# First-stage modulation sums: how the two partial accumulators are combined, with the `mac0` counts that go with it

A Trainium2 kernel in raw Bass, reviewed for correctness before it was run.

## The reference

~~~python
import math
import jax
import jax.numpy as jnp
from jax import lax
import numpy as np
D_MODEL = 2048
BATCH = 1
SEQ = 512
DEPTH = 1
CHUNK = 64
D_RNN = D_MODEL
LRU_HEADS = 8
LRU_BLOCK = D_RNN // LRU_HEADS
LRU_C = 8.0
CONV_W = 4
D_POOL = D_MODEL // 2
POOL_WINDOWS = (2, 4, 8, 16)
POOL_GROUPS = len(POOL_WINDOWS)
POOL_GW = D_POOL // POOL_GROUPS
N_BRANCH = 2
D_IN = 2 * D_RNN + D_POOL + N_BRANCH * D_MODEL
D_FF = 5632
FFN_CONV_W = 3
N_ADA = 6
EPS = 1e-6
kernel_name = "hybrid_rglru_pool_streaming_trunk"
def rms_norm(x, g):
    xf = x.astype(jnp.float32)
    y = xf * lax.rsqrt(jnp.mean(xf * xf, axis=-1, keepdims=True) + EPS)
    return (y * g.astype(jnp.float32)).astype(x.dtype)
def causal_dwconv(x, w, b):
    k_w = w.shape[0]
    s = x.shape[1]
    xp = jnp.pad(x, ((0, 0), (k_w - 1, 0), (0, 0)))
    y = b
    for k in range(k_w):
        y = y + xp[:, k:k + s] * w[k]
    return y
def _lru_combine(left, right):
    a1, b1 = left
    a2, b2 = right
    return a1 * a2, a2 * b1 + b2
def rg_lru(x, wa, ba, wx, bx, lam):
    bsz, s, _ = x.shape
    xh = x.reshape(bsz, s, LRU_HEADS, LRU_BLOCK)
    r = jax.nn.sigmoid((jnp.einsum('bshi,hij->bshj', xh, wa).reshape(bsz, s, D_RNN) + ba).astype(jnp.float32))
    i = jax.nn.sigmoid((jnp.einsum('bshi,hij->bshj', xh, wx).reshape(bsz, s, D_RNN) + bx).astype(jnp.float32))
    log_a = LRU_C * r * jax.nn.log_sigmoid(lam.astype(jnp.float32))
    a = jnp.exp(log_a)
    inp = jnp.sqrt(-jnp.expm1(2.0 * log_a)) * (i * x.astype(jnp.float32))
    _, h = lax.associative_scan(_lru_combine, (a, inp), axis=1)
    return h.astype(x.dtype)
def multiscale_pool(x, w, b, scale):
    bsz, s, _ = x.shape
    xg = x.reshape(bsz, s, POOL_GROUPS, POOL_GW).astype(jnp.float32)
    pos = jnp.arange(s, dtype=jnp.float32)
    pooled = []
    for g, win in enumerate(POOL_WINDOWS):
        xi = xg[:, :, g]
        cs0 = jnp.pad(jnp.cumsum(xi, axis=1), ((0, 0), (1, 0), (0, 0)))
        upper = cs0[:, 1:]
        lower = jnp.pad(cs0[:, :s + 1 - win], ((0, 0), (win - 1, 0), (0, 0)))
        count = jnp.minimum(pos + 1.0, float(win))[None, :, None]
        pooled.append((upper - lower) / count - xi)
    p = jnp.stack(pooled, axis=2).astype(x.dtype)
    y = jnp.einsum('bsgc,gcd->bsgd', p, w).reshape(bsz, s, D_POOL) + b
    return y * scale
def setup_inputs(seed: int = 0) -> dict:
    key = jax.random.key(seed)
    ks = jax.random.split(key, 32)
    L, D = DEPTH, D_MODEL
    f32 = jnp.float32
    def nrm(k, shape, fan_in, mult=1.0):
        return jax.random.normal(k, shape, f32) * (mult * fan_in ** -0.5)
    def small(k, shape, s=0.02):
        return jax.random.normal(k, shape, f32) * s
    u = jax.random.uniform(ks[10], (L, D_RNN), f32, 0.9, 0.999)
    sig = u ** (1.0 / LRU_C)
    lam = jnp.log(sig) - jnp.log1p(-sig)
    return {
        "x": jax.random.normal(ks[0], (BATCH, SEQ, D), f32),
        "c": jax.random.normal(ks[1], (BATCH, D), f32),
        "ada_w": nrm(ks[2], (L, D, N_ADA * D), D, 0.5),
        "ada_b": small(ks[3], (L, N_ADA * D)),
        "norm_mix_g": 1.0 + small(ks[4], (L, D)),
        "w_in": nrm(ks[5], (L, D, D_IN), D),
        "b_in": small(ks[6], (L, D_IN)),
        "conv_w": nrm(ks[7], (L, CONV_W, D_RNN), CONV_W),
        "conv_b": small(ks[8], (L, D_RNN)),
        "lru_wa": nrm(ks[9], (L, LRU_HEADS, LRU_BLOCK, LRU_BLOCK), LRU_BLOCK),
        "lru_ba": small(ks[11], (L, D_RNN)),
        "lru_wx": nrm(ks[12], (L, LRU_HEADS, LRU_BLOCK, LRU_BLOCK), LRU_BLOCK),
        "lru_bx": small(ks[13], (L, D_RNN)),
        "lru_lambda": lam,
        "pool_w": nrm(ks[14], (L, POOL_GROUPS, POOL_GW, POOL_GW), POOL_GW),
        "pool_b": small(ks[15], (L, D_POOL)),
        "pool_scale": 1.0 + small(ks[16], (L, D_POOL), 0.1),
        "proj_a": nrm(ks[17], (L, D_RNN, D), D_RNN),
        "proj_b": nrm(ks[18], (L, D_POOL, D), D_POOL),
        "w_out": nrm(ks[19], (L, D, D), D),
        "norm_ffn_g": 1.0 + small(ks[20], (L, D)),
        "w_up": nrm(ks[21], (L, D, 2 * D_FF), D),
        "ffn_conv_w": nrm(ks[22], (L, FFN_CONV_W, 2 * D_FF), FFN_CONV_W),
        "ffn_conv_b": small(ks[23], (L, 2 * D_FF)),
        "w_down": nrm(ks[24], (L, D_FF, D), D_FF),
        "final_g": 1.0 + small(ks[25], (D,)),
    }
def reference(x, c, ada_w, ada_b, norm_mix_g, w_in, b_in, conv_w, conv_b,
              lru_wa, lru_ba, lru_wx, lru_bx, lru_lambda, pool_w, pool_b,
              pool_scale, proj_a, proj_b, w_out, norm_ffn_g, w_up, ffn_conv_w,
              ffn_conv_b, w_down, final_g):
    c_act = jax.nn.silu(c)
    for l in range(DEPTH):
        mod = c_act @ ada_w[l] + ada_b[l]
        sh1, sc1, gt1, sh2, sc2, gt2 = [m[:, None, :] for m in jnp.split(mod, N_ADA, axis=-1)]
        h = rms_norm(x, norm_mix_g[l]) * (1.0 + sc1) + sh1
        z = h @ w_in[l] + b_in[l]
        x_rnn, g_rnn, x_pool, g_br = jnp.split(
            z, [D_RNN, 2 * D_RNN, 2 * D_RNN + D_POOL], axis=-1)
        xr = causal_dwconv(x_rnn, conv_w[l], conv_b[l])
        ya = rg_lru(xr, lru_wa[l], lru_ba[l], lru_wx[l], lru_bx[l], lru_lambda[l])
        ya = ya * jax.nn.gelu(g_rnn)
        yb = multiscale_pool(x_pool, pool_w[l], pool_b[l], pool_scale[l])
        gate_a, gate_b = jnp.split(jax.nn.sigmoid(g_br), N_BRANCH, axis=-1)
        merged = gate_a * (ya @ proj_a[l]) + gate_b * (yb @ proj_b[l])
        x = x + gt1 * (merged @ w_out[l])
        h = rms_norm(x, norm_ffn_g[l]) * (1.0 + sc2) + sh2
        up = causal_dwconv(h @ w_up[l], ffn_conv_w[l], ffn_conv_b[l])
        u_act, u_lin = jnp.split(up, 2, axis=-1)
        x = x + gt2 * ((jax.nn.silu(u_act) * u_lin) @ w_down[l])
    return rms_norm(x, final_g)
_drawn_inputs = setup_inputs
def setup_inputs(seed=0):
    import zlib
    import numpy as np
    out = dict(_drawn_inputs(seed))
    spreads = {}
    factors = {'norm_mix_g': 8.0,
     'b_in': 4.934,
     'conv_b': 4.944,
     'lru_wa': 2.674,
     'lru_ba': 45.294,
     'lru_bx': 21.689,
     'pool_b': 22.136,
     'pool_scale': 3.803,
     'norm_ffn_g': 8.0,
     'ffn_conv_b': 8.0,
     'final_g': 2.718}
    for name, (base, spread) in spreads.items():
        noise = np.random.default_rng([zlib.crc32(name.encode()), seed]).standard_normal(out[name].shape)
        drawn = base * np.exp(spread * noise) if base else spread * noise
        out[name] = jnp.asarray(drawn.astype(out[name].dtype))
    for name, factor in factors.items():
        out[name] = (out[name] * factor).astype(out[name].dtype)
    return out
~~~

## The kernel before

This version passed the check below.

Parts that the change does not touch are left out, as marked.

~~~python
import concourse.bass as bass
from concourse import mybir
from contextlib import ExitStack
F32 = mybir.dt.float32
F32R = mybir.dt.float32r
ALU = mybir.AluOpType
ACT = mybir.ActivationFunctionType
P = 128
KB = 1024
QT = 4
UC = 256
EPS = 1e-6
LRU_C = 8.0
WINDOWS = (2, 4, 8, 16)
PAD = 16
RAW, SPLIT = 4, 2
STAGE0 = 7
CHUNK = 2
STAGE = 4
MC = 512
class Steps:
    def __init__(self, sem):
# ... lines 23 to 34 left out
def trunk_kernel(nc, x, c, ada_w, ada_b, norm_mix_g, w_in, b_in, conv_w, conv_b, lru_wa, lru_ba, lru_wx,
                 lru_bx, lru_lambda, pool_w, pool_b, pool_scale, proj_a, proj_b, w_out, norm_ffn_g, w_up,
                 ffn_conv_w, ffn_conv_b, w_down, final_g, out):
    S, D = x.shape[1], x.shape[2]
    NT = D // P
    ST = S // P
    NQ = NT // QT
    DF = w_down.shape[1]
    GROUPS = DF // P // QT
    HEADS = lru_wa.shape[1]
    TAPS = conv_w.shape[1]
    PAIRS = NT // 2
    PT = pool_b.shape[1] // P
    GT, XP, GA, GB = NT, 2 * NT, 2 * NT + PT, 3 * NT + PT
# ... lines 49 to 51 left out
    U_PW = U_GB0 + NQ
    U_GB1 = U_PW + 2
    U_B = U_GB1 + NQ
    B_SEG = 6
    B_TURNS = 3
    EARLY = 2
    R_BLOCK = EARLY + 2 * B_TURNS
    U_B2 = U_B + 2 * B_SEG * B_TURNS
    U_R = U_B2 + 4
    R_SEG = 9
    R_HEADS = 4
    R_TURNS = HEADS // R_HEADS
    U_M = U_R + R_SEG * HEADS
    U_O = U_M + 8 * PAIRS
    U_F = U_O + 4 * PAIRS
    U_L = U_F + 16
    F_SEG = 24
    U_D = U_L + F_SEG * (GROUPS - 1)
    UNITS = U_D + 8
    TWO = R_TURNS
# ... lines 72 to 80 left out
    resid_spill = nc.dram_tensor("resid_spill", (P, NT, S), F32, kind="Internal").ap()
    pool_spill = nc.dram_tensor("pool_spill", (P, NT, S), F32, kind="Internal").ap()
    def by_tile(v):
        return v.rearrange("a (t p) -> (a t) p", p=P)
    FT = 2 * DF // P
    packs = [[("c", c), ("g_mix", norm_mix_g), ("ada_b", ada_b)],
# ... lines 87 to 91 left out
    NP = len(packs)
    place, pack_rows, param_loads = {}, [], []
    for n, pack in enumerate(packs):
        at = 0
        for name, v in pack:
            count = v.shape[0] * v.shape[1] // P
            place[name] = n * P + at
            param_loads.append((n, at, count, by_tile(v)))
            at += count
        assert at <= P
        pack_rows.append(at)
    ctx = ExitStack()
    with ctx:
        def sem(name):
            return ctx.enter_context(nc.semaphore(name))
        base = -(-nc.sbuf_base // 64) * 64
        top = [0]
        def at(name, shape, dt, offset):
# ... lines 110 to 112 left out
            top[0] = max(top[0], offset + size)
            return nc.alloc_sbuf_tensor_at(name, shape, dt, offset=base + offset)
        TILE = 4 * S
        PAIR = 2 * TILE
# ... lines 117 to 125 left out
        xn = at("xn", [P, NT, S], F32, B)
        ada_stage0 = at("ada_stage0", [P, STAGE0, CHUNK, MC], F32, B2)
        ada_acc0 = at("ada_acc0", [P, 2, MC], F32, B2 + STAGE0 * 4 * KB)
        yb_hi = at("yb_hi", [P, PT, S], F32R, B)
        yb_lo = at("yb_lo", [P, PT, S], F32R, B + 16 * KB)
# ... lines 131 to 160 left out
        W = Z1 + 7 * PAIR
        UNIT = 4 * QT * UC
# ... lines 163 to 165 left out
        K = W + (RAW + 2 * SPLIT) * UNIT
# ... lines 167 to 169 left out
        ident = at("ident", [P, P], F32, K2)
        ones = at("ones", [P, P], F32, K2 + 512)
        K3 = K2 + 1024
        names = ["cact", "gain1", "gain2", "lam_abs", "lam_neg", "sig_l", "ser_s", "ser_s2", "ser_p", "rate", "neg_rate"]
# ... lines 174 to 180 left out
        rstd_wide = at("rstd_wide", [P, ST, P], F32, K4 + 4 * MC)
        ada_acc1 = at("ada_acc1", [P, 2, MC], F32, K4 + 8 * MC)
        gate_a = at("gate_a", [P, 2, S], F32, K4 + 4 * MC)
        pb_in = at("pb_in", [P, 2, S], F32, K4 + 4 * MC + PAIR)
        assert base + top[0] <= nc.sbuf_usable_end, (base + top[0], nc.sbuf_usable_end)
        ps = ctx.enter_context(nc.psum_tensor("ps", [P, 8, S], F32))
        def col(name, t, n=1):
            if isinstance(t, int):
                return par[:, place[name] + t:place[name] + t + n]
            return par[:, bass.ds(t + place[name], n)]
        def cols(tensor, t, n=1):
            return tensor[:, t:t + n] if isinstance(t, int) else tensor[:, bass.ds(t, n)]
        SH1, SC1, GT1, SH2, SC2, GT2 = (k * NT for k in range(6))
        w_loaded = [sem(f"w_loaded{k}") for k in range(RAW)]
# ... lines 195 to 202 left out
        x_turned, xT_ready, xn_ready = sem("x_turned"), sem("xT_ready"), sem("xn_ready")
        mac0, shared0, reduced0, mod0_ready = sem("mac0"), sem("shared0"), sem("reduced0"), sem("mod0_ready")
        h_ready, h_hi, h_lo = sem("h_ready"), sem("h_hi"), sem("h_lo")
        spilled = sem("spilled")
        z_ready, pool_f, pool_hi_ready, pool_lo_ready = sem("z_ready"), sem("pool_f"), sem("pool_hi_ready"), sem("pool_lo_ready")
        yb_f, yb_hi_ready, yb_lo_ready = sem("yb_f"), sem("yb_hi_ready"), sem("yb_lo_ready")
        gate_ready, pb_made = sem("gate_ready"), sem("pb_made")
        mac, reduced, mod_ready = sem("mac"), sem("reduced"), sem("mod_ready")
        rate_in, lam_sig, rate_ready = sem("rate_in"), sem("lam_sig"), sem("rate_ready")
        r_ready, tanh_ready = sem("r_ready"), sem("tanh_ready")
        xr_ready, xr_hi_ready, xr_lo_ready = sem("xr_ready"), sem("xr_hi_ready"), sem("xr_lo_ready")
        gates_ready, decay_ready, decay_sq = sem("gates_ready"), sem("decay_ready"), sem("decay_sq")
        var_ready, root_ready, gelu_ready = sem("var_ready"), sem("root_ready"), sem("gelu_ready")
        ya_f, ya_hi_ready, ya_lo_ready = sem("ya_f"), sem("ya_hi_ready"), sem("ya_lo_ready")
        pb_back, merged_ready, mg_hi, mg_lo = sem("pb_back"), sem("merged_ready"), sem("mg_hi"), sem("mg_lo")
        resid_in = [sem(f"resid_in{q}") for q in range(NQ)]
        x2_ready, sq_ready, sq_used = sem("x2_ready"), sem("sq_ready"), sem("sq_used")
        sum2, var2, std2, xn2_ready, h2_ready = sem("sum2"), sem("var2"), sem("std2"), sem("xn2_ready"), sem("h2_ready")
        h2_hi, h2_lo = sem("h2_hi"), sem("h2_lo")
        tap_ready, conv_ready, silu_ready = sem("tap_ready"), sem("conv_ready"), sem("silu_ready")
        uf_ready, u_hi_ready, u_lo_ready, down_added = sem("uf_ready"), sem("u_hi_ready"), sem("u_lo_ready"), sem("down_added")
        scaled_ready, turned, rows_ready = sem("scaled_ready"), sem("turned"), sem("rows_ready")
        sum3, var3, std3, rstd3 = sem("sum3"), sem("var3"), sem("std3"), sem("rstd3")
        rows_act, rows_dve, out_stored = sem("rows_act"), sem("rows_dve"), sem("out_stored")
        steps_v = sem("steps_v")
        first_blocks = [b for q in range(NQ) for b in (SC1 // QT + q, SH1 // QT + q)]
        LATER = GT1 // QT
        CH = NT // CHUNK
        QC = 2 * CH
        SHARE = {b: () if b < 2 else ((0, 1), ())[b % 2] for b in range(2 * NQ)}
        def chunk_of(n):
            return n // CH, n % CH, n % CH in SHARE[n // CH]
        def summed(n):
            ours = sum(chunk_of(m)[2] for m in range(n + 1))
            return CHUNK * (n + 1 - ours) + (n + 1) // CH, ours
        X_BEFORE = {1: 0, 2: 1, 3: 2, 4: 3}
        UNIT_BEFORE = {11: 0, 12: 1, 18: 2, 20: 3}
        SPLIT_FIRST = 13
        SPLIT_AFTER = (9, 13, 17)
        split_due = {QC * (q + 1) + k: 3 * q + 2 + r for q in range(NQ - 1) for r, k in enumerate(SPLIT_AFTER)}
        h_lo_due = {QC * (q + 1) + 1: q for q in range(NQ - 1)}
        B_FEED = (0, 1, 2, 3)
        R_FEED = (0, 1, 2, 5)
        R_SUM = (1, 2, 4, 6)
        DVE_ROWS, ACT_ROWS = (0, 1), (2, 3)
        OUT_PARTS = (slice(0, D // 2), slice(D // 2, D - UC))
        MERGE_AT = {4: (0, 1), 5: (2, 3), 6: (4, 5)}
        EARLY_FEED = ((U_P3, U_P3 + 1, U_P3 + 3, U_GB0 + 1), (U_GB0 + 3, U_PW + 1, U_GB1, U_GB1 + 2))
        EARLY_SUM = ((U_P3 + 1, U_P3 + 2, U_GB0, U_GB0 + 2), (U_PW, U_GB1, U_GB1 + 1, U_GB1 + 3))
        LRU_UNITS = [U_R + R_SEG * k + 6 for k in range(R_HEADS)]
        assert sorted(u % RAW for u in LRU_UNITS) == list(range(RAW))
        def lru_extra(u):
            return sum(k % RAW == u % RAW and k <= u for k in LRU_UNITS), 1
        def win_of(p):
            return (win_a, win_b)[p % 2]
        def span(start, n):
            return slice(start, start + n) if isinstance(start, int) else bass.ds(start, n)
        block = ctx.enter_context(nc.Block())
        @block.sync
        def _(sp):
            def load(u, src, i=None, n=0, dst=None):
                if i is not None:
                    sp.wait_ge(lo_made, i * n + (u - RAW + 1))
                elif u >= RAW:
                    sp.wait_ge(lo_made, u - RAW + 1)
                sp.dma_start(w_raw[:, u % RAW] if dst is None else dst, src).then_inc(w_loaded[u % RAW], 16)
            def at_reg(v):
                return v if isinstance(v, int) else sp.snap(v)
            def win(tile, q):
                return win_v[:, q * QT:(q + 1) * QT, span(at_reg(tile * P), UC)]
            def ada0(n):
                blk, k = first_blocks[n // CH], n % CH
                if n >= STAGE0:
                    rows_done, shares_done = summed(n - STAGE0)
                    if chunk_of(n - STAGE0)[2]:
                        sp.wait_ge(shared0, shares_done)
                    else:
                        sp.wait_ge(mac0, rows_done)
                sp.dma_start(ada_stage0[:, n % STAGE0], ada_v[:, k * CHUNK:(k + 1) * CHUNK, blk * MC:(blk + 1) * MC]
                             ).then_inc(ada0_in[n % STAGE0], 16)
            def p_unit(u):
                return win(XP + 2 * (u % 3), u // 3) if u < U_P3 else win(XP + 6, u - U_P3)
            for n, a, count, v in param_loads:
                if n == 0:
                    sp.dma_start(pack_in[a:a + count, n], v).then_inc(pack0_in, 16)
            for n in range(QC * NQ):
                if n in X_BEFORE:
# ... lines 290 to 317 left out
            def proj_b_unit(j, k):
                return pb_v[:, k * QT:(k + 1) * QT, span(at_reg(j * UC), UC)]
            with sp.Fori(0, B_TURNS) as i:
                for half in range(2):
# ... lines 322 to 342 left out
            def out_unit(k, d):
                return wout_v[:, k * QT:(k + 1) * QT, span(at_reg(d * UC), UC)]
            for k in range(4):
                load(U_O + k, out_unit(k, 0))
# ... lines 347 to 356 left out
            def up(q, g, p):
                return wup_v[:, q * QT:(q + 1) * QT, span(at_reg(g * (QT * P) + ((p // 2) * UC + (p % 2) * DF)), UC)]
            def down(d, g):
                return wdn_v[:, span(at_reg(g * QT), QT), d * UC:(d + 1) * UC]
            for q in range(NQ):
                for p in range(4):
# ... lines 363 to 377 left out
        def _(pool):
            pool.memset(ones[:], 1.0).then_inc(const_ready, 1)
            pool.memset(ident[:], 0.0).then_inc(const_ready, 1)
            pool.wait_ge(const_ready, 2)
# ... lines 382 to 397 left out
        def _(pe):
            def products(u, outs, hi, lo, ks=range(QT), start=True, stop=True, slot_of=None, last=True, i=None, n=0,
# ... lines 400 to 403 left out
                order = [(m, a) for m in range(len(outs)) for a in range(len(ks))]
                if tile_ready is not None:
                    order.sort(key=lambda ma: ma[1])
                for m, a in order:
                        o, k = outs[m], ks[a]
                        if tile_ready is not None and m == 0:
                            pe.wait_ge(tile_ready, tile0 + k + 1)
                        block_of = k if slot_of is None else slot_of[a]
                        wh = w_hi[:, s, block_of, m * P:(m + 1) * P]
                        wl = w_lo[:, s, block_of, m * P:(m + 1) * P]
                        pe.matmul(o, wh, hi(k), start=start and a == 0, stop=False)
                        pe.matmul(o, wh, lo(k), start=False, stop=False)
                        mm = pe.matmul(o, wl, hi(k), start=False, stop=stop and a == len(ks) - 1)
                if last:
                    mm.then_inc(unit_done, 1)
            def banks(b):
                return [ps[:, b], ps[:, b + 1]]
            def tiles(hi, lo, q):
                return (lambda k: hi[:, q * QT + k]), (lambda k: lo[:, q * QT + k])
            def over_model(u, b, hi, lo, i=None, n=0, nq=NQ, qs=None):
                for q in range(nq) if qs is None else qs:
                    products(u + q, banks(b), *tiles(hi, lo, q), start=q == 0, stop=q == nq - 1, i=i, n=n)
            def turn_packs(ns):
                for n in ns:
                    r = pack_rows[n]
                    mm = pe.transpose(ps[:, 4 + n // 4, (n % 4) * P:(n % 4) * P + r], pack_in[0:r, n], ident[0:r, 0:r])
                mm.then_inc(par_turned, 1)
            pe.wait_ge(const_ready, 3)
            pe.wait_ge(pack0_in, 16 * sum(n == 0 for n, a, count, v in param_loads))
            turn_packs(range(1))
            for s in range(ST):
                pe.wait_ge(x_in[s], 16)
                for q in range(NQ):
                    if s:
                        pe.wait_ge(xT_ready, NQ * (s - 1) + q + 1)
                    for t in range(QT * q, QT * (q + 1)):
                        mm = pe.transpose(ps[:, q, (t % QT) * P:(t % QT + 1) * P], x_rows[:, s, t * P:(t + 1) * P], ident[:])
                    mm.then_inc(x_turned, 1)
            def spread(bank):
                for s in range(ST):
                    mm = pe.matmul(ps[:, bank, s * P:(s + 1) * P], rstd_wide[:, s], ident[:], start=True, stop=True)
                mm.then_inc(rstd_spread, 1)
            def position_sums(pairs, bank, sem_):
                pe.wait_ge(sq_used, pairs)
                for s in range(ST):
                    mm = pe.matmul(ps[:, bank, s:s + 1], sq_sum[:, s * P:(s + 1) * P], ones[:, 0:1], start=True, stop=True)
                mm.then_inc(sem_, 1)
            def share0(b):
                for k in SHARE[b]:
                    n = b * CH + k
                    pe.wait_ge(ada0_in[n % STAGE0], 16 * (n // STAGE0 + 1))
                    if k == SHARE[b][0]:
                        pe.wait_ge(mod0_ready, b - 1)
                    for r in range(CHUNK):
                        t = k * CHUNK + r
                        for m in range(QT):
                            mm = pe.matmul(ps[:, 6 + b % 2, b * QT + m:b * QT + m + 1],
                                           ada_stage0[:, n % STAGE0, r, m * P:(m + 1) * P], small["cact"][:, t:t + 1],
                                           start=k == SHARE[b][0] and r == 0 and m == 0, stop=False)
                    mm.then_inc(shared0, 1)
            def reduce0(b):
                pe.wait_ge(mac0, summed(CH * (b + 1) - 1)[0])
                for m in range(QT):
                    mm = pe.matmul(ps[:, 6 + b % 2, b * QT + m:b * QT + m + 1], ada_acc0[:, b % 2, m * P:(m + 1) * P],
                                   ones[:, 0:1], start=not SHARE[b] and m == 0, stop=m == QT - 1)
                mm.then_inc(reduced0, 1)
            def reduce(seg, bank, i=None, segs=0):
                pe.wait_ge(mac, NT * (seg + 1) if i is None else i * (segs * NT) + NT * (seg + 1))
                for m in range(QT):
                    mm = pe.matmul(ps[:, bank, m:m + 1], ada_acc[:, m * P:(m + 1) * P], ones[:, 0:1], start=True, stop=True)
                mm.then_inc(reduced, 1)
            pe.wait_ge(rstd_cast, 1)
            spread(6)
            pe.wait_ge(par_ready, 1)
            pe.wait_ge(params_in, 16 * sum(n > 0 for n, a, count, v in param_loads))
            turn_packs(range(1, NP))
            pe.wait_ge(rstd_ready, 1)
            reduce0(0)
            reduce0(1)
            for q in range(NQ):
                if q < NQ - 1:
                    share0(2 * q + 2)
                for p in range(3):
                    products(3 * q + p, banks(2 * p), *tiles(col_hi, col_lo, q), start=q == 0, stop=q == NQ - 1,
                             tile_ready=h_lo if p == 0 else None, tile0=QT * q)
                    if q < NQ - 1 and p != 1:
                        if p == 2:
                            share0(2 * q + 3)
                        reduce0(2 * q + 2 + p // 2)
            pe.wait_ge(mod0_ready, 2 * NQ)
            over_model(U_P3, 6, col_hi, col_lo)
            over_model(U_GB0, 0, col_hi, col_lo)
            pe.wait_ge(z_ready, len(WINDOWS))
            reduce(0, 7)
            pe.wait_ge(pool_lo_ready, len(WINDOWS))
# ... lines 499 to 548 left out
            for q in range(NQ):
                for p in range(4):
                    if q == 0 and p == 0:
                        products(U_F, banks(0), *tiles(col_hi, col_lo, 0), stop=False, tile_ready=h2_lo)
                        continue
# ... lines 554 to 556 left out
            def down(u, d, i=None):
                if d >= 2:
                    base_ = 0 if i is not None else 8 * (GROUPS - 1)
                    pe.wait_ge(down_added, base_ + d - 1 if i is None else i * 8 + (d - 1))
                products(u + d, banks(4 + 2 * (d % 2)), lambda k: u_hi[:, k], lambda k: u_lo[:, k], i=i, n=F_SEG)
# ... lines 562 to 569 left out
            def turn(d):
# ... lines 571 to 573 left out
                for s in range(ST):
                    for m in range(2):
                        o = ps[:, 2 * (d % 2) + s // 2, (s % 2) * UC + m * P:(s % 2) * UC + (m + 1) * P]
                        mm = pe.transpose(o, scaled[:, d % 2, m, s * P:(s + 1) * P], ident[:])
                mm.then_inc(turned, 1)
            for half in range(2):
                pe.wait_ge(u_lo_ready, 2 * GROUPS - 1 + half)
# ... lines 581 to 590 left out
        def _(act):
# ... lines 592 to 600 left out
            def feed(seg, quarter, i=None, segs=0):
                for t in range(STAGE * quarter, STAGE * (quarter + 1)):
# ... lines 603 to 606 left out
                    act.dma_start(ada_stage[:, t % STAGE], ada_v[:, t, span(start, MC)]).then_inc(ada_in[t % STAGE], 16)
            def biased(outs, b, func, name, tile, sem_, count=2):
                for m in range(count):
                    a_ = act.activation(outs[m], ps[:, b + m], func, bias=col(name, tile + m), scale=1.0)
                a_.then_inc(sem_, 1)
            for n, a, count, v in param_loads:
                if n:
                    act.dma_start(pack_in[a:a + count, n], v).then_inc(params_in, 16)
            act.wait_ge(par_ready, 1)
            act.activation(small["cact"][:], col("c", 0, NT), ACT.Sigmoid).then_inc(sig_c, 1)
# ... lines 617 to 722 left out
                        if k == 7:
                            act.wait_ge(tanh_ready, nth)
                            for m in range(2):
                                a_ = act.activation(decay[:, m], decay[:, m], ACT.Exp, scale=cols(small["neg_rate"], tile + m))
                            a_.then_inc(decay_ready, 1)
                            act.wait_ge(decay_ready, nth)
                            act.activation(z[:, :, PAD:], decay[:], ACT.Square).then_inc(decay_sq, 1)
                        if k == 8:
                            act.wait_ge(var_ready, nth)
                            act.activation(tanh_q[:], tanh_q[:], ACT.Sqrt).then_inc(root_ready, 1)
                            biased([gelu[:, m] for m in range(2)], 2, ACT.Gelu_apprx_tanh, "b_in", tile + GT, gelu_ready)
                            act.wait_ge(ya_f, nth)
                            act.activation(br_hi[:, bass.ds(act.snap(tile), 2)], gelu[:], ACT.Copy).then_inc(ya_hi_ready, 1)
            def merge_hi(d):
                act.wait_ge(merged_ready, d + 1)
                act.activation(col_hi[:, 2 * d:2 * d + 2], merged[:, 2 * d:2 * d + 2], ACT.Copy).then_inc(mg_hi, 1)
            def merge_position(k, i):
                split(U_M + k + 2, i, 8, TWO)
                if k == 2:
                    pair = 2 * i if isinstance(i, int) else act.snap(i * 2)
                    act.dma_start(pb_in[:], pool_spill[:, span(pair, 2)]).then_inc(pb_back, 16)
                if k == 3:
                    biased([gate_a[:, m] for m in range(2)], 0, ACT.Sigmoid, "b_in", i * 2 + GA, gate_ready)
            with act.Fori(0, PAIRS - 1) as i:
                for k in range(8):
                    merge_position(k, i)
            for k in range(8):
                merge_position(k, PAIRS - 1)
                for d in MERGE_AT.get(k, ()):
                    merge_hi(d)
            def squares(d, i=None, count=None):
                start = 2 * d if i is None else act.snap(i * 4 + 2 * d)
                act.wait_ge(x2_ready, d + 1 if i is None else i * 2 + (d + 1))
                act.activation(sq[:], resid[:, span(start, 2)], ACT.Square).then_inc(sq_ready, 1)
            merge_hi(PAIRS - 2)
            for k in range(8):
                split(U_O + k + 2, extra=TWO)
                if k == 0:
                    merge_hi(PAIRS - 1)
                if k % 4 == 3:
                    squares(k // 4)
            with act.Fori(0, 3) as i:
                for half in range(2):
                    for k in range(4):
                        split(U_O + 8 + half * 4 + k + 2, i, 8, TWO)
                        if k == 3:
                            squares(half + 2, i)
            act.wait_ge(var2, 1)
            act.activation(row_rstd[:], row_rstd[:], ACT.Sqrt).then_inc(std2, 1)
            def h2_tile(t):
                act.wait_ge(xn2_ready, t + 1)
                act.activation(h2f[:, t % QT], h2f[:, t % QT], ACT.Identity, bias=mod[:, SH2 + t:SH2 + t + 1],
                               scale=small["gain2"][:, t:t + 1]).then_inc(h2_ready, 1)
                act.wait_ge(h2_ready, t + 1)
                act.activation(col_hi[:, t], h2f[:, t % QT], ACT.Copy).then_inc(h2_hi, 1)
            def conv_post(pair, b, nth, i, g4):
                buf = conv_l if pair % 2 else conv_a
                if pair >= 2:
                    act.wait_ge(u_lo_ready if pair % 2 else silu_ready, 1 if i is None else i * 2 + 3)
                for m in range(2):
                    tile = (2 * (pair // 2) + m + (pair % 2) * (DF // P)) + g4
# ... lines 784 to 835 left out
                    if half:
                        act.wait_ge(turned, PAIRS)
                        a_ = act.activation(rows_out[:, s, D - UC:], ps[:, 3, (s % 2) * UC:(s % 2 + 1) * UC], ACT.Copy,
                                            scale=row_rstd[:, s:s + 1])
                    a_.then_inc(rows_act, 1)
        @block.vector
        def _(v):
            own = Steps(steps_v)
            def split(u, i=None, n=0):
                v.wait_ge(hi_made, u + 1 if i is None else i * n + (u + 1))
                v.tensor_tensor(w_lo[:, u % SPLIT], w_raw[:, u % RAW], w_hi[:, u % SPLIT].bitcast(F32), ALU.subtract
                                ).then_inc(lo_made, 1)
            def low(out_, full, high, sem_):
                v.tensor_tensor(out_, full, high.bitcast(F32), ALU.subtract).then_inc(sem_, 1)
            def take_packs(ns, turn):
                v.wait_ge(par_turned, turn)
                for n in ns:
                    last = v.tensor_copy(par[:, n * P:n * P + pack_rows[n]], ps[:, 4 + n // 4, (n % 4) * P:(n % 4) * P + pack_rows[n]])
                last.then_inc(par_ready, 1)
            take_packs(range(1), 1)
            v.wait_ge(par_ready, 1)
            v.wait_ge(sig_c, 1)
            v.wait_ge(const_ready, 3)
            cact = small["cact"]
            v.tensor_tensor(cact[:], cact[:], col("c", 0, NT), ALU.mult).then_inc(cact_ready, 1)
            v.wait_ge(cact_ready, 1)
            def mac_chunk0(n):
                b, k, shared = chunk_of(n)
                if shared:
                    return
                so_far = summed(n - 1)[0]
                v.wait_ge(ada0_in[n % STAGE0], 16 * (n // STAGE0 + 1))
                first = min(set(range(CH)) - set(SHARE[b]))
                if k == first and b >= 2:
                    v.wait_ge(reduced0, b - 1)
                for r in range(CHUNK):
                    t = k * CHUNK + r
                    w, acc = ada_stage0[:, n % STAGE0, r], (ada_acc0, ada_acc1)[r][:, b % 2]
                    if k == first:
                        v.tensor_scalar(acc, w, cact[:, t:t + 1], None, ALU.mult).then_inc(mac0, 1)
                    else:
                        v.wait_ge(mac0, so_far + r - 1)
                        v.scalar_tensor_tensor(acc, w, cact[:, t:t + 1], acc, ALU.mult, ALU.add).then_inc(mac0, 1)
                if k == CH - 1:
                    v.wait_ge(mac0, so_far + CHUNK)
                    v.tensor_tensor(ada_acc0[:, b % 2], ada_acc0[:, b % 2], ada_acc1[:, b % 2], ALU.add).then_inc(mac0, 1)
            def mod0(b):
                v.wait_ge(reduced0, b + 1)
                t = first_blocks[b] * QT
                if b % 2 == 0:
                    own.done(v.tensor_tensor(mod[:, t:t + QT], ps[:, 6 + b % 2, b * QT:(b + 1) * QT], col("ada_b", t, QT), ALU.add))
                    own.wait(v)
                    k = t - SC1
                    v.scalar_tensor_tensor(small["gain1"][:, k:k + QT], mod[:, t:t + QT], 1.0, col("g_mix", k, QT),
                                           ALU.add, ALU.mult).then_inc(mod0_ready, 1)
                else:
                    v.tensor_tensor(mod[:, t:t + QT], ps[:, 6 + b % 2, b * QT:(b + 1) * QT], col("ada_b", t, QT), ALU.add
                                    ).then_inc(mod0_ready, 1)
            def widen_rstd():
                own.done(v.reciprocal(row_rstd[:], row_rstd[:]))
                own.wait(v)
                for s in range(ST):
                    last = v.tensor_scalar(rstd_wide[:, s], ones[:], row_rstd[:, s:s + 1], None, ALU.mult)
                last.then_inc(rstd_cast, 1)
            def h_low(q):
                for t in range(QT * q, QT * (q + 1)):
                    v.wait_ge(h_hi, t + 1)
                    low(col_lo[:, t], xn[:, t], col_hi[:, t], h_lo)
            for n in range(QC * NQ):
                mac_chunk0(n)
                if n == 10:
                    take_packs(range(1, NP), 2)
                if n == 5:
                    v.wait_ge(sq_rows, ST)
                    v.tensor_scalar(row_rstd[:], row_sq[:], 1.0 / D, EPS, ALU.mult, ALU.add).then_inc(rstd_rows, 1)
                if n == 6:
                    v.wait_ge(std_rows, 1)
# ... lines 913 to 916 left out
                if n == SPLIT_FIRST:
                    split(0)
                    split(1)
                if n % CH == 2 and n > CH and n // CH % 2:
                    mod0(n // CH - 1)
                if n % QC == 0 and n:
                    mod0(n // CH - 1)
                if n in h_lo_due:
                    h_low(h_lo_due[n])
# ... lines 926 to 932 left out
            def pool_windows(p):
# ... lines 934 to 937 left out
                for r in range(p + 1):
                    dst = bufs[r % 2]
                    lo_ = 2 * step - 1
                    own.done(v.tensor_tensor(dst[:, :, lo_:], src[:, :, lo_:], src[:, :, lo_ - step:PAD + S - step], ALU.add))
                    if r == 1 and p == len(WINDOWS) - 1:
                        split(U_GB0 + 2)
                    own.wait(v)
# ... lines 945 to 952 left out
            def macs(seg, quarter, i=None, segs=0):
                for t in range(STAGE * quarter, STAGE * (quarter + 1)):
# ... lines 955 to 959 left out
                    else:
                        so_far = NT * seg + t
                        v.wait_ge(mac, so_far if i is None else i * (segs * NT) + so_far)
                        v.scalar_tensor_tensor(ada_acc[:], w, cact[:, t:t + 1], ada_acc[:], ALU.mult, ALU.add
                                               ).then_inc(mac, 1)
            def modulation(seg, bank, i=None, segs=0):
                t = (LATER + seg) * QT if i is None else v.snap(i * (segs * QT) + (LATER + seg) * QT)
                tb = (LATER + seg) * QT if i is None else i * (segs * QT) + (LATER + seg) * QT
                v.wait_ge(reduced, seg + 1 if i is None else i * segs + (seg + 1))
                v.tensor_tensor(mod[:, span(t, QT)], ps[:, bank, 0:QT], col("ada_b", tb, QT), ALU.add).then_inc(mod_ready, 1)
            def position(u):
                if u != U_GB0:
# ... lines 972 to 991 left out
            v.wait_ge(lam_sig, 1)
            step_(v.tensor_scalar(sm["ser_p"][:], sm["sig_l"][:], -1.0, 2.0, ALU.mult, ALU.add))
            step_(v.reciprocal(sm["ser_s"][:], sm["ser_p"][:]))
            step_(v.tensor_tensor(sm["ser_s"][:], sm["ser_s"][:], sm["sig_l"][:], ALU.mult))
            step_(v.tensor_tensor(sm["ser_s2"][:], sm["ser_s"][:], sm["ser_s"][:], ALU.mult))
            step_(v.tensor_scalar(sm["ser_p"][:], sm["ser_s2"][:], 1.0 / 17, None, ALU.mult))
            for odd in (15, 13, 11, 9, 7, 5, 3):
                step_(v.scalar_tensor_tensor(sm["ser_p"][:], sm["ser_p"][:], 1.0 / odd, sm["ser_s2"][:], ALU.add, ALU.mult))
            step_(v.scalar_tensor_tensor(sm["ser_p"][:], sm["ser_p"][:], 1.0, sm["ser_s"][:], ALU.add, ALU.mult))
            step_(v.tensor_scalar(sm["lam_neg"][:], sm["lam_neg"][:], 0.0, None, ALU.max))
            step_(v.scalar_tensor_tensor(sm["rate"][:], sm["ser_p"][:], 2.0, sm["lam_neg"][:], ALU.mult, ALU.add))
            step_(v.tensor_scalar(sm["neg_rate"][:], sm["rate"][:], -LRU_C, None, ALU.mult))
            v.tensor_scalar(sm["rate"][:], sm["rate"][:], LRU_C, None, ALU.mult).then_inc(rate_ready, 1)
            for k in range(2):
                position(U_PW + k)
                for g in (2 * k, 2 * k + 1):
                    if g:
                        v.wait_ge(yb_lo_ready, g)
                    for m in range(2):
                        last = v.tensor_scalar(ybf[:, m], ps[:, (2, 4, 6, 0)[g] + m], col("pool_b", 2 * g + m),
                                               col("pool_s", 2 * g + m), ALU.add, ALU.mult)
                    last.then_inc(yb_f, 1)
                    v.wait_ge(yb_hi_ready, g + 1)
# ... lines 1015 to 1094 left out
            def merge_position(k, i):
                split(U_M + k + 2, i, 8)
                if k == 7:
# ... lines 1098 to 1100 left out
                    pair = 2 * i if isinstance(i, int) else v.snap(i * 2)
                    v.tensor_tensor(merged[:, span(pair, 2)], gate_a[:], pb_in[:], ALU.add).then_inc(merged_ready, 1)
            def merge_lo(d):
                v.wait_ge(mg_hi, d + 1)
# ... lines 1105 to 1110 left out
            for k in range(8):
                merge_position(k, PAIRS - 1)
                for d in MERGE_AT.get(k, ()):
                    merge_lo(d)
            def add_squares(count):
                v.wait_ge(sq_ready, count)
                if not isinstance(count, int) or count > 1:
                    v.wait_ge(sq_used, count - 1)
                step_(v.tensor_tensor(sq_sum[:], sq_sum[:], sq[:, 0], ALU.add))
                v.tensor_tensor(sq_sum[:], sq_sum[:], sq[:, 1], ALU.add).then_inc(sq_used, 1)
            def add_out(d, b, i=None):
                tile = 2 * d if i is None else i * 4 + 2 * d
# ... lines 1123 to 1151 left out
            v.wait_ge(sum2, 1)
            v.tensor_scalar(row_rstd[:], ps[:, 4, 0:ST], 1.0 / D, EPS, ALU.mult, ALU.add).then_inc(var2, 1)
            v.wait_ge(std2, 1)
            widen_rstd()
# ... lines 1156 to 1227 left out
            v.wait_ge(sum3, 1)
            v.tensor_scalar(row_rstd[:], ps[:, 4, 0:ST], 1.0 / D, EPS, ALU.mult, ALU.add).then_inc(var3, 1)
            v.wait_ge(std3, 1)
            v.reciprocal(row_rstd[:], row_rstd[:]).then_inc(rstd3, 1)
# ... lines 1232 to 1240 left out
_INS = ['x', 'c', 'ada_w', 'ada_b', 'norm_mix_g', 'w_in', 'b_in', 'conv_w', 'conv_b', 'lru_wa', 'lru_ba', 'lru_wx',
        'lru_bx', 'lru_lambda', 'pool_w', 'pool_b', 'pool_scale', 'proj_a', 'proj_b', 'w_out', 'norm_ffn_g', 'w_up',
        'ffn_conv_w', 'ffn_conv_b', 'w_down', 'final_g']
_OUTS = [((1, 512, 2048), 'float32')]
def kernel(**inputs):
# ... lines 1246 to 1251 left out
    for name in _INS:
        a = _np.ascontiguousarray(inputs[name])
        arrays[f"in_{name}_dram"] = a
        args.append(nc.dram_tensor(f"in_{name}_dram", a.shape, _mybir.dt.from_np(a.dtype), kind="ExternalInput").ap())
    for i, (shape, dtype) in enumerate(_OUTS):
        dt = _mybir.dt.from_np(_np.dtype(dtype))
        args.append(nc.dram_tensor(f"out_{i}_dram", shape, dt, kind="ExternalOutput").ap())
# ... lines 1259 to 1263 left out
~~~

## The change

The modulation products for the first eight blocks are accumulated on VectorE into two partial sums, `ada_acc0` and `ada_acc1`. Previously VectorE added them together at the end of each block before TensorE reduced over partitions. Now TensorE reduces both partial sums into the same PSUM columns, which takes a dependent add and its wait off VectorE for every block. `summed` and `so_far` are recounted for the missing increment, and an unused argument of `squares` is dropped.

~~~diff
--- before.py
+++ after.py
@@ -233,9 +233,9 @@
         def chunk_of(n):
             return n // CH, n % CH, n % CH in SHARE[n // CH]
         def summed(n):
             ours = sum(chunk_of(m)[2] for m in range(n + 1))
-            return CHUNK * (n + 1 - ours) + (n + 1) // CH, ours
+            return CHUNK * (n + 1 - ours), ours
         X_BEFORE = {1: 0, 2: 1, 3: 2, 4: 3}
         UNIT_BEFORE = {11: 0, 12: 1, 18: 2, 20: 3}
         SPLIT_FIRST = 13
         SPLIT_AFTER = (9, 13, 17)
@@ -463,10 +463,12 @@
                     mm.then_inc(shared0, 1)
             def reduce0(b):
                 pe.wait_ge(mac0, summed(CH * (b + 1) - 1)[0])
                 for m in range(QT):
-                    mm = pe.matmul(ps[:, 6 + b % 2, b * QT + m:b * QT + m + 1], ada_acc0[:, b % 2, m * P:(m + 1) * P],
-                                   ones[:, 0:1], start=not SHARE[b] and m == 0, stop=m == QT - 1)
+                    for acc in (ada_acc0, ada_acc1):
+                        mm = pe.matmul(ps[:, 6 + b % 2, b * QT + m:b * QT + m + 1], acc[:, b % 2, m * P:(m + 1) * P],
+                                       ones[:, 0:1], start=not SHARE[b] and m == 0 and acc is ada_acc0,
+                                       stop=m == QT - 1 and acc is ada_acc1)
                 mm.then_inc(reduced0, 1)
             def reduce(seg, bank, i=None, segs=0):
                 pe.wait_ge(mac, NT * (seg + 1) if i is None else i * (segs * NT) + NT * (seg + 1))
                 for m in range(QT):
@@ -749,9 +751,9 @@
             for k in range(8):
                 merge_position(k, PAIRS - 1)
                 for d in MERGE_AT.get(k, ()):
                     merge_hi(d)
-            def squares(d, i=None, count=None):
+            def squares(d, i=None):
                 start = 2 * d if i is None else act.snap(i * 4 + 2 * d)
                 act.wait_ge(x2_ready, d + 1 if i is None else i * 2 + (d + 1))
                 act.activation(sq[:], resid[:, span(start, 2)], ACT.Square).then_inc(sq_ready, 1)
             merge_hi(PAIRS - 2)
@@ -862,9 +864,9 @@
             def mac_chunk0(n):
                 b, k, shared = chunk_of(n)
                 if shared:
                     return
-                so_far = summed(n - 1)[0]
+                so_far = summed(n)[0] - CHUNK
                 v.wait_ge(ada0_in[n % STAGE0], 16 * (n // STAGE0 + 1))
                 first = min(set(range(CH)) - set(SHARE[b]))
                 if k == first and b >= 2:
                     v.wait_ge(reduced0, b - 1)
@@ -875,11 +877,8 @@
                         v.tensor_scalar(acc, w, cact[:, t:t + 1], None, ALU.mult).then_inc(mac0, 1)
                     else:
                         v.wait_ge(mac0, so_far + r - 1)
                         v.scalar_tensor_tensor(acc, w, cact[:, t:t + 1], acc, ALU.mult, ALU.add).then_inc(mac0, 1)
-                if k == CH - 1:
-                    v.wait_ge(mac0, so_far + CHUNK)
-                    v.tensor_tensor(ada_acc0[:, b % 2], ada_acc0[:, b % 2], ada_acc1[:, b % 2], ALU.add).then_inc(mac0, 1)
             def mod0(b):
                 v.wait_ge(reduced0, b + 1)
                 t = first_blocks[b] * QT
                 if b % 2 == 0:
~~~

## The check

The check is the build for the chip, then a run in the instruction-level simulator with its race detector on. The run must end, and the outputs must be finite and agree with the reference within bounds. The ways it can end:

A. it passes
B. a data race: two accesses to the same memory (SBUF, PSUM or DRAM) that nothing orders, a PSUM bank conflict among them
C. a semaphore race: a wait that different increments can meet, or an increment or clear that is not ordered with a wait and can change what the wait sees
D. deadlock or hang: instructions wait on each other for ever, whether the build finds the cycle, the simulator stops, or the run times out
E. NaN or inf turns up in an output or on the way
F. wrong values: finite, but they differ from the reference by more than the check allows
G. a read of memory that was never written or still holds another tile's data, or an access out of bounds
H. the build refuses the kernel: no space, an operand or instruction that the hardware rules do not allow, or a check of the builder such as low-precision accumulation
I. the chip stops the program with an error

## The review, before the run

Constants used: NT = 16, CHUNK = 2, CH = 8, NQ = 4, so there are 8 blocks and 64 chunks. `SHARE` is `(0, 1)` for blocks 2, 4 and 6 and empty for the others.

**`mac0` counts (highest risk).** Each unshared chunk now increments twice and nothing else in the code shown increments `mac0`.
- `summed(n)[0]` is `CHUNK * (n + 1 - ours)`, which gives 16 after block 0, 32 after block 1, 44 after block 2, 60 after block 3 and 116 at the end. This matches 58 unshared chunks times two.
- `so_far = summed(n)[0] - CHUNK` is evaluated only for unshared n, because shared chunks return first. It therefore equals the count before the chunk.
- At n = 9, `so_far` is 18. The r = 0 wait is 17, which is chunk 8's write of `ada_acc0`; the r = 1 wait is 18, its write of `ada_acc1`.
- At n = 19, across the shared chunks, `so_far` is 34. The waits are 33 and 34, the two writes of chunk 18.

**PE reads of the accumulators.** `pe.wait_ge(mac0, summed(CH * (b + 1) - 1)[0])` reaches the last r = 1 update of block b, since k = 7 is never shared. Both accumulators are then complete. Both halves were fully written by the `tensor_scalar` at `k == first`, so there is no unwritten read.

**Reuse of accumulator halves.** Block b+2 overwrites `[:, b % 2]` after `v.wait_ge(reduced0, b - 1)`, taken with its own b. That count requires `reduce0` of the block two earlier. The increment sits on the final `mm`, now m = 3 with `ada_acc1`, so the new reads are covered. The wait precedes the r loop and protects both tensors.

**Aliasing of `ada_acc1`.** This needs care because PE is a new reader.
- `ada_acc1` occupies K4 + 8·MC to K4 + 16·MC.
- `rstd_wide` ends at K4 + 8·MC, so it does not overlap.
- `gate_a` and `pb_in` do overlap. They are filled in the merge phase, after PE units that follow `reduce0(7)` in program order.
- `reduce0(7)` is issued at q = 2, before the q = 3 products.

**Staging slots.** `ada0(n)` waits for `summed(n - STAGE0)[0]`, which counts both macs reading that slot. The removed add never read `ada_stage0`. Shared slots still use `shared0`.

**PSUM bits.** The Trainium skill's PSUM page says a starting matmul clears the bits of the whole bank for the quadrants written; later ones add where the bit is set and overwrite elsewhere.
- With an empty `SHARE`, only m = 0 with `ada_acc0` starts. Its `ada_acc1` partner adds. For m = 1 to 3 the first matmul overwrites and the second adds.
- With shares, `share0` started the bank and `reduce0` never starts, so all four columns add.
- Products between `share0` and `reduce0` use banks 0 to 5, so no foreign start intervenes.
- The stop flag remains on the last matmul of the block, as before.

**Bank 6/7 conflicts.** `share0(b)` waits `mod0_ready >= b - 1`. For odd blocks, `reduce0(3)` waits for `mac0` at 60, reached at n = 31, after `mod0(1)` at n = 16 on the in-order VectorE queue. The same holds for blocks 5 and 7.

**Lost ordering.** The removed add also made VectorE wait for its own macs. Later VectorE overwrites of these areas follow a `reduced0` wait, which already implies the macs, so no edge is missing.

**Deadlock.** Every changed threshold is met by earlier VectorE work. For example, `mod0(6)` at n = 58 needs `reduce0(6)`, which needs `mac0` at 100, reached at n = 55. The DMA and PE waits are no stricter than before.

**Numerics and build.** Summing two fp32 partials in PSUM differs only by rounding order. Operand shapes and dtypes equal the existing reduction's. `squares` is called only with `d` and `i` in the visible code.

The place that deserves least trust is the left-out code: a literal `mac0` threshold there would be stale. Visible waits all derive from `summed` or `so_far`.

Chances: A 93%, B 2%, C 1%, D 1.5%, E 0.3%, F 1.2%, G 0.5%, H 0.4%, I 0.1%.

Forecast: A.

## The result

The version passed the check.

## Which parts matter

Each of these was run through the same check:

- the change without its part at lines 237 to 237 (from `return CHUNK * (n + 1 - ours) + (n + 1) // CH, ours`) of the kernel before: deadlocked ("DeadlockException: Deadlock detected! / simulate(): machine quiescent with 44 timeline(s) still parked — deadlock: /   core 0 I-1216: parked on SemWait { wait: SyncWait { sync_type: semaphore, id: 146, ant_name: Some("spilled"), wait_mode: sem_ge_imm, wait_value: Some(32), wait_reg: None }, receive_overhead_ns: 8 }")
- the change without its part at lines 467 to 468 (from `mm = pe.matmul(ps[:, 6 + b % 2, b * QT + m:b * QT + m + 1], ada_acc0[:`) of the kernel before: gave wrong values ("output 0 (1, 512, 2048): relative error 4.825e-01 (under 2e-2 is asked for); farthest at (0, 383, 994): 3.112260103225708 for -11.08165454864502")
- the change without its part at lines 879 to 881 (from `if k == CH - 1:`) of the kernel before: failed with a data race ("RaceCondition: Single-core race (core 0) / READ(ada_acc0_59) without proper synchronization with prior op WRITE(ada_acc0_59) which is DVE instruction #26, but this READ is only synchronized with DVE instructions through #25. / Prior Instruction I-8282 : DVE TensorScalarPtr wait:S[ada0_in1]>=32 out=[dt.float32@ada_acc0_59_set+512:[[1024, 128], [1, 512]]] in=[dt.float32@ada_stage0_58_set+1024:[[7168, 128], [1, 512]], dt.float32@cact_97_set:[[16, 128], [1, 1]]] op0=AluOpType.mult reverse0=False op1=AluOpType.bypass reverse1=False apply_transpose=False is_te")

## Why

The change removes one `mac0` increment and one VectorE add per block. It holds because three things moved together: the producer, the counts derived from it, and the reader. Each of the three has a run without it.

**The counts.** Every unshared chunk now increments `mac0` exactly twice, and `return CHUNK * (n + 1 - ours), ours` counts exactly that. The value is 16 after block 0, 32 after block 1, 44 after block 2, 60 after block 3 and 116 at the end.

With the old formula kept, `so_far` is 32 at n = 15, while only 30 increments precede that chunk. In code order the increments come from the chunk's own two macs, and the wait `v.wait_ge(mac0, so_far + r - 1)` stands in front of the first of them. It asks for 31, so VectorE waits for an increment it has not yet issued. The run did deadlock. The printed line names a wait on `spilled` for 32, not this one; that n = 15 is the origin is worked out from the code.

**The removed add.** With the add left in and the counts lowered, the waits after block 0 are met too early, in block 1 by one increment. The printed write waits for `ada0_in1` at 32, writes `ada_acc0` at offset 512 and reads slot 1, first row. That fits only n = 8, r = 0.

Chunk 9, r = 0 waits for 17. The surplus increment of block 0 already supplies 17, so the wait no longer covers chunk 8's write. This agrees with the report, which says the read is synchronised through #25 and the write is #26. The reading instruction itself is cut off in the text, so naming chunk 9 is an inference from the counts.

In the passing version the 17th increment is chunk 8's r = 0 write.

**The reader.** `for acc in (ada_acc0, ada_acc1):` now brings the second partial sum into the same PSUM column. Without it only `ada_acc0` is reduced, so the odd row tiles of the unshared chunks are lost. That run gave a relative error of 4.825e-01.

**The PSUM flags.** The start condition ends in `and acc is ada_acc0`, so at most the first matmul of a block starts. The Trainium skill's PSUM page says a later matmul adds where the bit is set and overwrites where it is clear. Hence the `ada_acc1` matmul adds in every column. Dropping that condition would let the second matmul of column 0 overwrite the first partial in blocks without a share (not run).

**Reuse of the halves.** Block b + 2 passes `v.wait_ge(reduced0, b - 1)`, taken with its own block number, before overwriting either accumulator. The increment behind it hangs on the last matmul of `reduce0`, now the `ada_acc1` one, and the skill's TensorE page says matmuls complete in program order. Of the later owners, `gate_a` and `pb_in` come long after `pe.wait_ge(mod0_ready, 2 * NQ)`. That count needs all eight reductions, since each `mod0` waits for `reduced0` first.

**Edits with no run of their own.** `so_far = summed(n)[0] - CHUNK` equals `summed(n - 1)[0]` for every unshared n under the new formula, so that line alone decides nothing. The dropped `count` argument of `squares` is unused in the visible code.

The evidence does not settle whether the change saves time: it trades one VectorE add per block for four more TensorE matmuls, and no timing is shown.

## On a chip

The pass rests on the simulator's model of accumulation into PSUM; the `has_written` rule given above is one measured on trn2, so the pairwise adds should behave alike, though no chip run is shown. Exact rounding of the two partial sums and the speed of the longer TensorE reduction are left open; nothing shown covers either.

## The review in hindsight

The forecast was right. The deciding step was the count with real numbers: "At n = 9, `so_far` is 18. The r = 0 wait is 17, which is chunk 8's write of `ada_acc0`". By the counts, that is the edge which the run with the old add left in lost by one increment. The totals "16 after block 0, 32 after block 1" likewise separate the passing version from the run with the old formula. The check that only the first matmul starts, and that the `ada_acc1` partner adds, closed the numerical side.

One step was thinner than the rest. The reuse of `ada_acc1`'s bytes by `gate_a` and `pb_in` was closed by program order, "after PE units that follow `reduce0(7)`", without a quoted wait. `pe.wait_ge(mod0_ready, 2 * NQ)` would have supplied one for the TensorE side.

The stated doubt, a literal `mac0` threshold in unseen code, did not turn up as a failure.

## What to carry to other kernels

When an increment is removed, recount every wait derived from it, at the first trips after the removal point and at later ones, where the difference adds up: by the counts, one run here hung only at the second block's last chunk on thresholds left too high, and another raced on a surplus increment that met a wait one write early. When a combining step moves to another engine, check that the new reader takes every partial. For sums in PSUM, check that only the first matmul of the group starts, since a later start would overwrite.
